# A change to a kernel

A Trainium2 kernel in raw Bass for eight cores. Each change is traced through the code before it is run; then its result is given, and at the end why.

## The inputs

From the reference program:

~~~python
D_MODEL = 1024
BATCH = 1
SEQ = 16384
DEPTH = 1
DEC_BATCH = 32
DEC_SEQ = 1
PAST_LEN = 16384
W_ATT = D_MODEL // 2
HD_ATT = 64
H_ATT = W_ATT // HD_ATT
DILATIONS = ((128, 1), (512, 4), (2048, 16))
MAX_WINDOW = max(w for w, _ in DILATIONS)
Q_BLOCK = 128
N_BUCKETS = 32
MAX_EXACT = N_BUCKETS // 2
BUCKET_MAX_DIST = MAX_WINDOW
W_RET = D_MODEL - W_ATT
H_RET = 4
DK_RET = W_RET // H_RET
DV_RET = W_RET // H_RET
RET_CHUNK = 128
ROPE_BASE = 10000.0
W_MIX = W_ATT + W_RET
D_FF = 4 * D_MODEL
SPLITS = (W_ATT, W_ATT, W_ATT, H_RET * DK_RET, H_RET * DK_RET, H_RET * DV_RET, H_RET * DV_RET)
D_IN = sum(SPLITS)
ALPHA = (2.0 * DEPTH) ** 0.25
BETA = (8.0 * DEPTH) ** -0.25
LN_EPS = 1e-5
GN_EPS = 1e-6
F32 = jnp.float32
def setup_inputs(seed: int = 0) -> dict:
    key = jax.random.key(seed)
    ks = jax.random.split(key, 16)
    nrm = jax.random.normal
    win_buf = min(MAX_WINDOW, PAST_LEN)
    col_scale = np.ones((D_IN,), np.float32)
    offs = np.cumsum((0,) + SPLITS)
    col_scale[offs[2]:offs[3]] = BETA
    col_scale[offs[5]:offs[6]] = BETA
    return {
        'x_prompt': nrm(ks[0], (BATCH, SEQ, D_MODEL), F32),
        'x_sample': nrm(ks[1], (DEC_BATCH, DEC_SEQ, D_MODEL), F32),
        'cache_kv_win': nrm(ks[2], (DEPTH, DEC_BATCH, win_buf, 2, H_ATT, HD_ATT), F32),
        'state_ret': 0.5 * nrm(ks[3], (DEPTH, DEC_BATCH, H_RET, DK_RET, DV_RET), F32),
        'w_in': nrm(ks[4], (DEPTH, D_MODEL, D_IN), F32) * D_MODEL ** -0.5 * jnp.asarray(col_scale),
        'rel_bias': 0.5 * nrm(ks[5], (N_BUCKETS, H_ATT), F32),
        'w_out': nrm(ks[6], (DEPTH, W_MIX, D_MODEL), F32) * W_MIX ** -0.5 * BETA,
        'ln1_g': 1.0 + 0.05 * nrm(ks[7], (DEPTH, D_MODEL), F32),
        'ln1_b': 0.02 * nrm(ks[8], (DEPTH, D_MODEL), F32),
        'w_up': nrm(ks[9], (DEPTH, D_MODEL, D_FF), F32) * D_MODEL ** -0.5,
        'w_down': nrm(ks[10], (DEPTH, D_FF, D_MODEL), F32) * D_FF ** -0.5 * BETA,
        'ln2_g': 1.0 + 0.05 * nrm(ks[11], (DEPTH, D_MODEL), F32),
        'ln2_b': 0.02 * nrm(ks[12], (DEPTH, D_MODEL), F32),
    }
~~~

## The kernel

This version passes the check below. Parts that the changes do not touch are left out, as marked.

~~~python
import math
import numpy as np
import concourse.bass as bass
import concourse.mybir as mybir
from concourse.bass_utils import run_bass_kernel_spmd
F32 = mybir.dt.float32
BF16 = mybir.dt.bfloat16
ALU = mybir.AluOpType
AF = mybir.ActivationFunctionType
AX = mybir.AxisListType
NCORES = 8
NHALO = 42
HJ = (6, 11, 21, 42)
T = 2048
ALPHA = 2.0 ** 0.25
# ... lines 16 to 19 left out
class Count:
    def __init__(self, sem):
        self.sem = sem
        self.n = 0
    def up(self, ins):
        self.n += 1
        ins.then_inc(self.sem, 1)
    def hold(self, e):
        e.wait_ge(self.sem, self.n)
# ... lines 29 to 41 left out
def first_plan():
# ... lines 43 to 64 left out
    samp_units = [("q", NHALO), ("k", NHALO), ("sv", NHALO), ("qr", NHALO), ("kr", NHALO), ("vr", NHALO), ("gate", NHALO)]
    own_units = [[(what, NHALO + 1 + i) for what in ("gate", "vr", "qr", "kr")] for i in range(16)]
    place, act_after, dve_after, bank, before = {}, {}, {}, {}, {}
    na = nd = 0
    last = {}
    for u in sum(halo_units, []) + sum(group_units, []) + samp_units + sum(own_units, []):
        place[u] = len(place)
        second = u[0] in ("qr", "kr", "vr", "gate") and u[1] > NHALO
        bank[u] = 4 + place[u] % 2 if second else 1 + place[u] % 4
        before[u] = last.get(bank[u])
        last[bank[u]] = u
        own_rows = (u[0] == "kT" and u[1] >= 4) or (u[0] == "v" and u[1] >= 16)
        na += u[0] in ("kT", "qT", "q", "v", "vr", "gate")
        nd += u[0] in ("qr", "kr", "k", "sv", "gate") or own_rows
# ... lines 79 to 81 left out
COL = {"q": 0, "qT": 0, "k": 1, "kT": 1, "v": 2, "sv": 2, "qr": 3, "kr": 4, "vr": 5, "gate": 6}
def build():
# ... lines 84 to 90 left out
    xo = din("xo", [T, 1024]).ap()
    xs = din("xs", [128, 1024]).ap()
# ... lines 93 to 118 left out
    y_p = dout("y_p", [T, 1024]).ap()
    y_s = dout("y_s", [4, 1024]).ap()
    kTp = dout("kTp", [512, T]).ap()
    vp = dout("vp", [T, 512]).ap()
# ... lines 123 to 126 left out
    OB = [dscr("OB%d" % i, [T, VROW], F32) for i in range(2)]
    OL = dscr("OL", [T + 128, 512], F32).ap()
    GS = dscr("GS", [T + 128, 512], BF16).ap()
    ATTt = dscr("ATT", [T + 128, 512], BF16)
# ... lines 131 to 141 left out
    def sem(name):
        return nc.alloc_semaphore(name=name)
# ... lines 144 to 174 left out
    KT = az.get(4 * 4096, BF16).rearrange("p (c t) -> p c t", c=4)
    QT = az.get(4 * 2048, BF16).rearrange("p (c r a) -> p c r a", c=4, r=4)
    EB = ay.get(3 * 8 * 256, BF16).rearrange("p (i h q) -> p i h q", i=3, h=8)
# ... lines 178 to 200 left out
    SLOT = [0, 2, 1, 3, 4, 6, 5, 7]
# ... lines 202 to 263 left out
    yacc = [ay.get(1024, F32) for _ in range(2)] + [az.get(1024, F32) for _ in range(5)]
    ln1g_sb, ln1b_sb, ln2g_sb, ln2b_sb = [az.get(1024, F32) for _ in range(4)]
# ... lines 266 to 268 left out
    ot2 = [az.get(512, F32) for _ in range(2)]
# ... lines 270 to 345 left out
    for p in range(NHALO):
# ... lines 347 to 349 left out
        if p in near_at:
            g, q = divmod(near_at.index(p), 4)
# ... lines 352 to 390 left out
    def sp_first(e):
        consts = [(vtab, c_vtab), (kdec, c_kdec), (identf, c_ident), (jflip, c_jflip), (delta, c_delta), (drow, c_drow)]
        def stored(u):
# ... lines 394 to 418 left out
            elif what == "gate":
                e.wait_ge(s_evd, dve_after[u])
                e.dma_start(out=GS[T:T + 128, :], in_=g_s).then_inc(s_sqw, 16)
        cs_in(e, 0)
        for dst, src in consts:
            e.dma_start(out=dst, in_=src).then_inc(s_const, 16)
# ... lines 425 to 553 left out
    def act_read(e, u):
# ... lines 555 to 557 left out
        src = ps[bank[u]]
        e.wait_ge(s_pj, place[u] + 1)
        if what == "kT":
            if u[1] >= 4:
                e.wait_ge(s_evd, dve_after[u])
            ins = e.activation(out=KT[:, u[2], u[1] * 512:(u[1] + 1) * 512], in_=src, func=AF.Copy)
        elif what == "qT":
            ins = e.activation(out=QT[:, u[2], :, (u[1] - 4) * 128:(u[1] - 3) * 128],
                               in_=src.rearrange("p (a r) -> p r a", r=4), func=AF.Copy, scale=0.125)
        elif what == "q":
            e.wait_ge(s_kTo[3], 16 * 4)
            ins = e.activation(out=sq_f, in_=src, func=AF.Copy, scale=0.125)
        elif what == "v":
# ... lines 571 to 576 left out
            ins = e.activation(out=va[:, :, 0:64], in_=src.rearrange("p (h d) -> p h d", h=8), func=AF.Copy)
        elif what == "vr" and u[1] == P_SAMP:
            e.wait_ge(s_kTo[2], 16 * 4)
            ins = e.activation(out=v_f, in_=src, func=AF.Copy)
        elif what == "vr":
# ... lines 582 to 584 left out
            ins = e.activation(out=v_bb[r % 3][:, c0:512], in_=src[:, c0:512], func=AF.Copy)
        else:
            if u[1] >= P_OWN + 1:
                e.wait_ge(s_evd, dve_after["gate", u[1] - 1])
            ins = e.activation(out=th_s if u[1] == P_SAMP else th, in_=src, func=AF.Tanh, scale=0.5)
# ... lines 590 to 596 left out
    def act_first(e, own):
        for what, x in first:
# ... lines 599 to 605 left out
            elif what == "flip":
                e.wait_ge(s_flip, x + 1)
                dst, src = EB[:, x // 8, SLOT[x % 8], :], ps[5][:, 0:256]
                if x < 8:
                    dst = dst.rearrange("p (k r a) -> p k r a", k=2, r=4)
                    src = src.rearrange("p (k a r) -> p k r a", k=2, r=4)
                e.activation(out=dst, in_=src, func=AF.Copy).then_inc(s_eba, 1)
        e.wait_ge(s_vm, 3)
        e.activation(out=mfin[0:1, 3:4], in_=mfin[0:1, 3:4], func=AF.Sqrt).then_inc(s_am, 1)
    def dve_read(e, u):
        what = u[0]
        src = ps[bank[u]]
        if what == "kT" and u[1] >= 4:
# ... lines 619 to 621 left out
            e.tensor_copy(out=k_f4[u[2]], in_=src).then_inc(s_evd, 1)
        elif what == "k":
            e.wait_ge(s_pj, place[u] + 1)
            e.wait_ge(s_kTo[0], 16 * 4)
            e.tensor_copy(out=k_f4[0], in_=src).then_inc(s_evd, 1)
        elif what == "v" and u[1] >= 16:
# ... lines 628 to 631 left out
            e.tensor_copy(out=v_f2[i % 2], in_=src).then_inc(s_evd, 1)
        elif what == "sv":
            e.wait_ge(s_pj, place[u] + 1)
            e.wait_ge(s_vpo[0], 16 * 8)
            e.tensor_copy(out=v_f2[0], in_=src).then_inc(s_evd, 1)
        elif what == "gate":
# ... lines 638 to 642 left out
            e.scalar_tensor_tensor(out=dst, in0=t, scalar=1.0, in1=src, op0=ALU.add, op1=ALU.mult).then_inc(s_evd, 1)
        elif what in ("qr", "kr"):
# ... lines 645 to 652 left out
            psv = src.rearrange("p (h two d) -> p h two d", h=4, two=2)
# ... lines 654 to 661 left out
    def dve_state(e, p):
# ... lines 663 to 670 left out
        for h in range(h0s[p], 4):
            hs = slice(h * 128, (h + 1) * 128)
            if kind == "own":
                ins = e.scalar_tensor_tensor(out=S_f[:, hs], in0=S_f[:, hs], scalar=float(GAM[h] ** 128),
                                             in1=ps[b][:, hs], op0=ALU.mult, op1=ALU.add)
            else:
                ins = e.scalar_tensor_tensor(out=S_f[:, hs], in0=ps[b][:, hs],
                                             scalar=float(GAM[h] ** (128 * (NHALO - 1 - idx))),
                                             in1=S_f[:, hs], op0=ALU.mult, op1=ALU.add)
        ins.then_inc(s_S, 1)
    def dve_first(e, own):
# ... lines 682 to 684 left out
        own.hold(e)
# ... lines 686 to 703 left out
        own.up(e.tensor_reduce(out=mfin[0:8, 0:1], in_=mxn[0:8, 5:12:2], axis=AX.X, op=ALU.max))
        own.up(e.tensor_reduce(out=mfin[0:8, 1:2], in_=mxn[0:8, 4:12:2], axis=AX.X, op=ALU.max))
        own.up(e.tensor_reduce(out=mfin[0:8, 2:3], in_=mxn[0:8, 0:4], axis=AX.X, op=ALU.max))
        own.hold(e)
# ... lines 708 to 711 left out
        own.up(e.tensor_copy(out=mfin[0:1, 5:7], in_=ps[7][0:1, 0:2]))
        own.hold(e)
# ... lines 714 to 717 left out
        own.up(e.tensor_copy(out=negm, in_=ps[6][:, 0:1]))
    def pool_combine(e, u):
# ... lines 720 to 727 left out
        elif what in ("qr", "kr"):
# ... lines 729 to 739 left out
            e.tensor_tensor(out=dv[:, h0:4, 1, :], in0=rv[2], in1=rv[3], op=ALU.add).then_inc(s_rot, 1)
# ... lines 741 to 747 left out
    def pool_first(e, own):
# ... lines 749 to 761 left out
        def squares(u):
            what, g = u
            for c in range(4):
# ... lines 765 to 769 left out
                if what == "kT":
                    src = KT[:, c, g * 512:(g + 1) * 512]
                else:
                    src = QT[:, c, :, (g - 4) * 128:(g - 3) * 128]
                    dst = dst.rearrange("p (r a) -> p r a", r=4)
                e.tensor_tensor(out=dst, in0=src, in1=src, op=ALU.mult).then_inc(s_sqd, 1)
# ... lines 776 to 788 left out
        for what, x in first:
# ... lines 790 to 801 left out
            elif what == "taps":
# ... lines 803 to 807 left out
                for i, dil in enumerate(DILS):
                    src = bass.AP(cache, (b * 2048 + 2048 - 128 * dil) * 1024, [[dil * 1024, 128], [1, 1024]])
                    e.dma_start(out=taps[3 * b + i], in_=src).then_inc(s_taps, 16)
# ... lines 811 to 841 left out
    def sp_sample(e):
        e.wait_ge(s_oret, 1)
        e.dma_start(out=OL[T:T + 128, :], in_=oret_s).then_inc(s_out, 16)
# ... lines 845 to 851 left out
        e.dma_start(out=ATT[T:T + 128, :], in_=att_ns).then_inc(s_out, 16)
        e.wait_ge(s_out, 80)
    def pool_sample(e):
        e.tensor_scalar(out=krot_f, in0=krot_f, scalar1=float(128.0 ** -0.5), scalar2=None, op0=ALU.mult).then_inc(s_krs, 1)
    def dve_sample(e, own):
# ... lines 857 to 871 left out
        for b in range(4):
            for i in range(3):
                k = 3 * b + i
                own.up(e.tensor_tensor(out=prod2[k % 2], in0=taps[k][:, 0:512], in1=qbc[:, b, :], op=ALU.mult))
                own.hold(e)
                e.tensor_reduce(out=Lall[:, i, b * 8:(b + 1) * 8], in_=prod2[k % 2].rearrange("p (h d) -> p h d", h=8),
                                axis=AX.X, op=ALU.add).then_inc(s_lg, 1)
        e.wait_ge(s_qkv32, 48)
        e.wait_ge(s_bs, 1)
        own.up(e.tensor_tensor(out=prod1[S32, :], in0=k32[S32, :], in1=q32[S32, :], op=ALU.mult))
        own.hold(e)
        own.up(e.tensor_reduce(out=sm[S32, 0:1], in_=prod1[S32, :], axis=AX.X, op=ALU.add))
        own.hold(e)
        own.up(e.tensor_scalar(out=Lg[S32, 128:387:129], in0=bs_sb[S32, 128:387:129], scalar1=sm[S32, 0:1], scalar2=None,
                               op0=ALU.add))
        e.wait_ge(s_ltr, 1)
        for i in range(3):
            ts = slice(i * 129, i * 129 + 128)
            own.up(e.tensor_tensor(out=Lg[S32, ts], in0=bs_sb[S32, ts], in1=ps[1][0:32, i * 128:(i + 1) * 128], op=ALU.add))
        own.hold(e)
        own.up(e.tensor_reduce(out=sm[S32, 1:2], in_=Lg[S32], axis=AX.X, op=ALU.max))
        own.hold(e)
        e.tensor_scalar(out=sm[S32, 2:3], in0=sm[S32, 1:2], scalar1=-1.0, scalar2=None, op0=ALU.mult).then_inc(s_mx, 1)
        e.wait_ge(s_krs, 1)
        own.up(e.tensor_tensor(out=prod4[0:4, :], in0=qrot_f[0:4, :], in1=krot_f[0:4, :], op=ALU.mult))
        own.hold(e)
        own.up(e.tensor_reduce(out=qk[0:4, :], in_=prod4[0:4, :].rearrange("p (h d) -> p h d", h=4), axis=AX.X, op=ALU.add))
        own.hold(e)
        own.up(e.tensor_tensor(out=oin[0:4, :].rearrange("p (h d) -> p h d", h=4),
                               in0=v_f[0:4, :].rearrange("p (h d) -> p h d", h=4),
                               in1=qk[0:4, :].unsqueeze(2).broadcast_to([4, 4, 128]), op=ALU.mult))
        e.wait_ge(s_scr, 1)
        e.wait_ge(s_sin, 32)
        own.up(e.tensor_tensor(out=oret_s[0:4, :], in0=ps[3][0:4, :], in1=gam[0:4, :], op=ALU.mult))
        own.hold(e)
        e.tensor_tensor(out=oret_s[0:4, :], in0=oret_s[0:4, :], in1=oin[0:4, :], op=ALU.add).then_inc(s_oret, 1)
        e.wait_ge(s_pp, 1)
        own.up(e.tensor_tensor(out=sm[S32, 4:5], in0=Pp[S32, 128:129], in1=Pp[S32, 257:258], op=ALU.add))
        own.hold(e)
        own.up(e.tensor_tensor(out=sm[S32, 4:5], in0=sm[S32, 4:5], in1=Pp[S32, 386:387], op=ALU.add))
        own.up(e.reciprocal(out=sm[S32, 5:6], in_=sm[S32, 3:4]))
        own.hold(e)
        e.wait_ge(s_ptr, 2)
        for b in range(4):
            hs = slice(b * 8, (b + 1) * 8)
            src = ps[2][:, 0:96].rearrange("p (i m) -> p i m", i=3)[:, :, hs]
            own.up(e.tensor_copy(out=pz_hi[:, :, b, hs], in_=src))
            own.hold(e)
            e.tensor_tensor(out=pz_lo[:, :, b, hs], in0=src, in1=pz_hi[:, :, b, hs], op=ALU.subtract).then_inc(s_pz, 1)
        for b in range(4):
            e.wait_ge(s_skv, b + 1)
            for h in range(4):
                hs = slice(h * 128, (h + 1) * 128)
                ins = e.scalar_tensor_tensor(out=st[:, b * 4 + h, :], in0=st[:, b * 4 + h, :], scalar=float(GAM[h]),
                                             in1=ps[4 + b][:, hs], op0=ALU.mult, op1=ALU.add)
            ins.then_inc(s_snew, 1)
        e.wait_ge(s_spv, 1)
        own.up(e.tensor_tensor(out=prod4[S32, :], in0=ps[0][0:32, :], in1=hmask[S32, :], op=ALU.mult))
        own.hold(e)
        own.up(e.tensor_reduce(out=o32[S32], in_=prod4[S32, :].rearrange("p (h d) -> p d h", h=8), axis=AX.X, op=ALU.add))
        own.hold(e)
        own.up(e.scalar_tensor_tensor(out=o32[S32], in0=v32[S32, :], scalar=sm[S32, 4:5], in1=o32[S32], op0=ALU.mult, op1=ALU.add))
        own.hold(e)
# ... lines 935 to 1021 left out
    def sp_second(e):
# ... lines 1023 to 1056 left out
        for H in range(NH + 1):
            i, r = divmod(H, R)
# ... lines 1059 to 1067 left out
            if r == 2 and own(i):
                e.wait_ge(s_evd, dve_after["gate", P_OWN + i])
# ... lines 1070 to 1078 left out
    def pe_second(e):
# ... lines 1080 to 1143 left out
        for H in range(NH + 1):
            i, r = divmod(H, R)
            if H < NH:
                score(*divmod(H, 2))
# ... lines 1148 to 1150 left out
            if H:
                value(*divmod(H - 1, 2))
# ... lines 1153 to 1160 left out
    def act_second(e):
# ... lines 1162 to 1178 left out
        for H in range(NH):
            i, r = divmod(H, R)
            exps(*divmod(H, 2))
            if r == 0 and own(i - 2):
                out_copy(i - 2)
            if r == 1 and own(i):
                act_read(e, ("gate", P_OWN + i))
# ... lines 1186 to 1191 left out
    def dve_second(e):
        def out(b):
# ... lines 1194 to 1199 left out
                    e.wait_ge(s_obw[b % 2], ob_stored(b // 2))
                e.tensor_copy(out=dst, in_=o).then_inc(s_od, 1)
            else:
                m = b - 32
                e.wait_ge(s_obs, m + 1)
                if m < 2:
                    e.wait_ge(s_obw[b % 2], ob_stored(16))
                else:
                    e.wait_ge(s_at1, m - 1)
                e.tensor_tensor(out=dst, in0=ob_in[m % 2][0].rearrange("p (two x) -> p two x", two=2), in1=o,
                                op=ALU.add).then_inc(s_od, 1)
                e.wait_ge(s_od, b + 1)
                e.reciprocal(out=rden[m % 2], in_=ob_st[b % 2].rearrange("p (h d) -> p h d", h=8)[:, :, 64]).then_inc(s_rd, 1)
        def weights(b, half):
            hsl = slice(half * 1024, (half + 1) * 1024)
            e.wait_ge(s_exp, 2 * b + half + 1)
            if b >= 2:
                e.wait_ge(s_pv, 2 * (b - 2) + half + 1)
            e.tensor_tensor(out=PTm[b % 2][:, hsl], in0=Pexp[b % 2][:, hsl],
                            in1=EB[:, blocks[b][0], half * 4:(half + 1) * 4, :].rearrange("p h q -> p (h q)"),
                            op=ALU.mult).then_inc(s_ptm, 1)
        def q_decayed(i):
            e.wait_ge(s_kqT, i + 1)
            if i >= 2:
                e.wait_ge(s_ro, i - 1)
            if i == 0:
                e.wait_ge(s_const2, 32)
            e.tensor_tensor(out=gT2[i % 2][:, 0:512], in0=kqT[:, 0:512], in1=qdec, op=ALU.mult).then_inc(s_qd, 1)
        def scores_decayed(i):
            e.wait_ge(s_sc, i + 1)
            if i:
                e.wait_ge(s_ro, i)
            e.tensor_tensor(out=sT_b, in0=ps[7], in1=dmt, op=ALU.mult).then_inc(s_sT, 1)
        for H in range(NH + 1):
            i, r = divmod(H, R)
            if r == 0 and own(i - 1):
                dve_read(e, ("kr", P_OWN + i - 1))
            if r == 2 and own(i):
                dve_read(e, ("gate", P_OWN + i))
            if r == 2 and own(i - 2):
                dve_state(e, P_OWN + i - 2)
            if r == 3 and own(i - 1):
                q_decayed(i - 1)
            if r == 4 and own(i - 1):
                scores_decayed(i - 1)
            if H < NH:
                weights(*divmod(H, 2))
            if r == 3 and own(i):
                dve_read(e, ("qr", P_OWN + i))
            if H % 2 == 0 and H:
                out(H // 2 - 1)
    def pool_second(e):
        def load_x(i):
            if i >= 3:
                e.wait_ge(s_pj, place["kr", P_OWN + i - 3] + 1)
            e.dma_start(out=xown[i % 3].rearrange("p c t -> p (c t)"), in_=xt[NHALO + i]).then_inc(s_xo[i % 3], 16)
        load_x(0)
        load_x(1)
        for H in range(NH + 1):
            i, r = divmod(H, R)
            if r == 0 and own(i):
                if i + 2 < 16:
                    load_x(i + 2)
                if 2 <= i < 10:
                    c = i - 2
                    e.dma_start(out=w_out_sb[:, c, :], in_=w_out[c * 128:(c + 1) * 128, :]).then_inc(s_wo, 16)
            if r == 0 and own(i - 1):
                pool_combine(e, ("kr", P_OWN + i - 1))
            if r == 4 and own(i):
                pool_combine(e, ("qr", P_OWN + i))
            if H >= 64 and H % 2 == 0 and H < NH:
                m = H // 2 - 32
                e.wait_ge(s_obi[m % 2], 32 * (m // 2 + 1))
                e.tensor_tensor(out=ob_in[m % 2][0], in0=ob_in[m % 2][0], in1=ob_in[m % 2][1], op=ALU.add).then_inc(s_obs, 1)
            if H >= 66 and H % 2 == 0:
                n = H // 2 - 33
                e.wait_ge(s_rd, n + 1)
                if n >= 2:
                    e.wait_ge(s_attw[n % 2], 16 * (n // 2))
                e.tensor_tensor(out=att_st[n % 2].rearrange("p (h d) -> p h d", h=8),
# ... lines 1280 to 1285 stand in the diff
    s_ot, s_at, s_xf = s_attw, s_olw, s_obw + s_obi
    OT0, AT0, XF0 = 128, 128, (ob_stored(16), ob_stored(16), 256, 256)
    s_gt = [sem("gate_in%d" % i) for i in range(2)]
    s_gvar = sem("group_var")
    s_gsd = sem("group_sd")
    s_gn = sem("group_normed")
    s_yrb = sem("gated")
    s_ytr = sem("gated_transposed")
    s_yT = sem("gated_T_copied")
    s_mix = sem("mixed")
    s_rr = sem("residual_summed")
# ... lines 1297 to 1302 stand in the diff
    s_up = sem("up_projected")
    s_ups = sem("sample_up_projected")
    s_rel = sem("relu_done")
    s_rels = sem("sample_relu_done")
    s_hT = sem("squared")
    s_hTs = sem("sample_squared")
    s_dn = sem("down_projected")
    s_dns = sem("sample_down_projected")
    s_yad = sem("y_added")
    s_yads = sem("sample_y_added")
    s_nrm = sem("y_normed")
    s_aff = sem("y_affine")
    s_y = [sem("y_stored%d" % i) for i in range(7)]
    def bank_use(g, kind, k):
        return g * 40 + (k if kind == "up" else 32 + k)
    def bank_freed(e, use):
        if use < 4:
            return
        g, k = divmod(use - 4, 40)
        if k < 32:
            e.wait_ge(s_rel, g * 32 + k + 1)
# ... lines 1324 to 1356 stand in the diff
        for dst, src in ((ln1g_sb, ln1g), (ln1b_sb, ln1b), (ln2g_sb, ln2g), (ln2b_sb, ln2b)):
            e.dma_start(out=dst, in_=bass.AP(src, 0, [[0, 128], [1, 1024]])).then_inc(s_lnp, 16)
        tile_in(2)
        x_in(2)
        for q in range(3, 7):
            tile_in(q)
            if q < 6:
                x_in(q)
        for g in range(4):
            for t in range(4):
                if 7 + 4 * g + t < NQ:
                    tile_in(7 + 4 * g + t)
                if 6 + 4 * g + t < NQ:
                    x_in(6 + 4 * g + t)
        for i in range(7):
            e.wait_ge(s_y[i], 16 * len([q for q in range(NQ) if q % 7 == i]))
    def pe_output(e):
        def gated(q):
            e.wait_ge(s_yrb, q + 1)
            if q:
                e.wait_ge(s_yT, q)
            e.wait_ge(s_at[q % 2], AT0 + 16 * (q // 2 + 1))
            for c in range(4):
                e.transpose(psb[6][:, c * 128:(c + 1) * 128], att_t2[q % 2][:, c * 128:(c + 1) * 128], identb)
            for h in range(4):
                ins = e.transpose(psb[6][:, 512 + h * 128:640 + h * 128], yrb2[q % 2][:, h * 128:(h + 1) * 128], identb)
# ... lines 1383 to 1390 stand in the diff
                if q >= 2:
                    e.wait_ge(s_rr, 2 * (q - 2) + half + 1)
                if q >= 5:
                    e.wait_ge(s_rr, 2 * (q - 1) + half + 1)
                for c in range(8):
                    ins = e.matmul(ps[b], lhsT=gT2[q % 2][:, c * 128:(c + 1) * 128], rhs=w_out_sb[:, c, nsl],
                                   start=c == 0, stop=c == 7)
                ins.then_inc(s_mix, 1)
        def x1_transposes(q):
            e.wait_ge(s_x1b, q + 1)
            if q:
# ... lines 1402 to 1414 stand in the diff
                    e.wait_ge(s_wup[rk % 4], 16 * (rk // 4 + 1))
                use = bank_use(g, "up", k)
                bank_freed(e, use)
                if use == 0:
                    e.wait_ge(s_rr, 8)
# ... lines 1420 to 1437 stand in the diff
                ins.then_inc(s_dns, 1)
        def down(rd):
            g, t = divmod(rd, 4)
            e.wait_ge(s_hT, 32 * (g + 1))
            for half in range(2):
                use = bank_use(g, "down", 2 * t + half)
                bank_freed(e, use)
                for c in range(32):
                    ins = e.matmul(ps[use % 4], lhsT=hT[:, c, t * 128:(t + 1) * 128],
                                   rhs=wdn[:, c, half * 512:(half + 1) * 512], start=c == 0, stop=c == 31)
# ... lines 1448 to 1473 stand in the diff
            e.wait_ge(s_gvar, q + 1)
            e.activation(out=gst[:, 32:36], in_=gst[:, 32:36], func=AF.Sqrt).then_inc(s_gsd, 1)
        def gated_T(q):
            e.wait_ge(s_ytr, q + 1)
            if q >= 2:
                e.wait_ge(s_mix, 2 * (q - 1))
            e.activation(out=gT2[q % 2], in_=psb[6], func=AF.Copy).then_inc(s_yT, 1)
        def ln_sd(which, q):
            k = ln_no[which, q]
            e.wait_ge(s_var, k + 1)
            e.activation(out=stats[:, 14:15], in_=stats[:, 14:15], func=AF.Sqrt).then_inc(s_sd, 1)
        def x1_bf16(q):
            e.wait_ge(s_ln, q + 1)
            if q:
                e.wait_ge(s_x1t, q)
# ... lines 1489 to 1507 stand in the diff
                e.wait_ge(s_up, hk + 1)
# ... lines 1509 to 1550 stand in the diff
                own.up(e.bn_stats(out=gst[:, h * 6:h * 6 + 6], in_=o[:, h * 128:(h + 1) * 128]))
            own.hold(e)
            for h in range(4):
# ... lines 1554 to 1559 stand in the diff
            own.up(e.scalar_tensor_tensor(out=gst[:, 36:40], in0=gst[:, 24:32:2], scalar=-1.0, in1=gst[:, 32:36],
                                          op0=ALU.mult, op1=ALU.mult))
            own.hold(e)
            for h in range(4):
                hs = slice(h * 128, (h + 1) * 128)
# ... lines 1565 to 1571 stand in the diff
            own.hold(e)
# ... lines 1573 to 1578 stand in the diff
            own.up(e.scalar_tensor_tensor(out=stats[:, 15:16], in0=stats[:, 12:13], scalar=-1.0, in1=stats[:, 14:15],
                                          op0=ALU.mult, op1=ALU.mult))
            own.hold(e)
            return e.tensor_scalar(out=src, in0=src, scalar1=stats[:, 14:15], scalar2=stats[:, 15:16], op0=ALU.mult, op1=ALU.add)
        def ln1(q):
            e.wait_ge(s_xf[q % 4], XF0[q % 4] + 16 * (q // 4 + 1))
            for half in range(2):
                nsl = slice(half * 512, (half + 1) * 512)
                e.wait_ge(s_mix, 2 * q + half + 1)
# ... lines 1588 to 1610 stand in the diff
                e.wait_ge(s_dn, n)
# ... lines 1612 to 1638 stand in the diff
            e.wait_ge(s_gn, q + 1)
            e.wait_ge(s_gt[sl], 16 * (q // 2 + 1))
            if q >= 2:
                e.wait_ge(s_ytr, q - 1)
            e.tensor_tensor(out=yrb2[sl], in0=ot2[sl], in1=gt2[sl], op=ALU.mult).then_inc(s_yrb, 1)
        def up(g):
            for k in range(32):
                hk = 32 * g + k
                e.wait_ge(s_rel, hk + 1)
                if g:
                    e.wait_ge(s_dn, 8 * g)
# ... lines 1650 to 1683 stand in the diff
            sp_first(e)
            barrier(e, 1)
            sp_sample_loads(e)
            sp_sample(e)
            barrier(e, 2)
            sp_second(e)
            barrier(e, 3)
            sp_output(e)
        @block.tensor
        def _(e):
            pe_first(e)
            barrier(e, 1)
            pe_sample(e)
            barrier(e, 2)
            pe_second(e)
            barrier(e, 3)
            pe_output(e)
        @block.scalar
        def _(e):
            own = Count(c_act)
            act_first(e, own)
            barrier(e, 1)
            act_sample(e)
            barrier(e, 2)
            act_second(e)
            barrier(e, 3)
            act_output(e)
        @block.vector
        def _(e):
            own = Count(c_dve)
            dve_first(e, own)
            barrier(e, 1)
            dve_sample(e, own)
            barrier(e, 2)
            dve_second(e)
            barrier(e, 3)
            dve_output(e, own)
        @block.gpsimd
        def _(e):
            own = Count(c_pool)
            pool_first(e, own)
            barrier(e, 1)
            pool_sample(e)
            barrier(e, 2)
            pool_second(e)
            barrier(e, 3)
            pool_output(e, own)
    return nc
def _t5_bucket(dist):
    dist = np.asarray(dist)
    d_f = np.maximum(dist, 1).astype(np.float32)
    large = 16 + (np.log(d_f / np.float32(16)) / np.float32(math.log(2048 / 16)) * np.float32(16)).astype(np.int32)
    large = np.minimum(large, 31)
    return np.where(dist < 16, dist, large)
def _constants(core):
    c = {}
    c["c_ident"] = np.eye(128, dtype=np.float32)
    c["c_jflip"] = np.ascontiguousarray(np.eye(128, dtype=np.float32)[::-1])
    half = 64
    inv_freq = (np.float32(1.0) / (np.float32(10000.0) ** np.linspace(0.0, 1.0, half, dtype=np.float32))).astype(np.float32)
    cs = np.zeros((NHALO + 17, 128, 2, 64), np.float32)
    for ti in range(NHALO + 17):
        if ti < NHALO + 16:
            pos = (core * T - NHALO * 128 + ti * 128 + np.arange(128)).astype(np.float32)
        else:
            pos = np.full(128, 16384, np.float32)
        ang = (pos[:, None] * inv_freq[None, :]).astype(np.float32)
        cs[ti, :, 0, :] = np.cos(ang)
        cs[ti, :, 1, :] = np.sin(ang)
    c["c_cs"] = cs.reshape((NHALO + 17) * 128, 128)
    vt = np.ones((128, 33), np.float32)
    if core == 0:
        vt[:, 0:16] = 0.0
    c["c_vtab"] = vt
    lg = np.log(np.array(GAM, np.float64))
    kk = np.arange(128)[:, None]
    qq = np.arange(128)[None, :]
    dmt = np.zeros((128, 4, 128), np.float64)
    qdec = np.zeros((128, 4, 128), np.float64)
    kdec = np.zeros((128, 4, 128), np.float64)
# ... lines 1764 to 1805 left out
def kernel(x_prompt, x_sample, cache_kv_win, state_ret, w_in, rel_bias, w_out,
# ... lines 1807 to 1814 left out
    for c in range(NCORES):
        m = {}
        m["xo"] = xp[c * T:(c + 1) * T]
        xh_ = np.zeros((NHALO * 128, 1024), np.float32)
        lo = c * T - NHALO * 128
        if c > 0:
            xh_[max(0, -lo):] = xp[max(lo, 0):c * T]
        xs = np.zeros((128, 1024), np.float32)
        xs[0:4] = x_sample[c * 4:(c + 1) * 4, 0]
        m["xs"] = xs
        rows = np.concatenate([xh_, m["xo"], xs], axis=0)
# ... lines 1826 to 1841 left out
    y_prompt = np.concatenate([R[c]["y_p"] for c in range(NCORES)], axis=0)[None]
    y_sample = np.concatenate([R[c]["y_s"] for c in range(NCORES)], axis=0)[:, None, :]
    kv_win_prompt = np.stack([R[7]["kTp"].T.reshape(2048, 8, 64), R[7]["vp"].reshape(2048, 8, 64)], axis=1)[None, None]
# ... lines 1845 to 1850 left out
~~~

## The check

Each version is built for the chip and then run in the instruction-level simulator with its race detector on. The run must end, and the outputs must be finite and agree with the reference within bounds. A version can fail by a data race, a semaphore race, a deadlock, NaN or inf, wrong values, a read of memory that it has not written, or a refusal by the build. The simulator fills memory that was never written with NaN and refuses most reads of bytes that still belong to an earlier tile. The race detector takes semaphore waits and drains, with what follows from them, as order. Queue order serves between TensorE's matmuls and transposes, except in the row-tile case below; on another engine it does not order a compute instruction's write after an earlier compute instruction's read, whatever the distance. It also counts as data races, when nothing orders them, two engines on one PSUM bank and 32-partition quadrant, reads included; two matmuls from different row tiles of one tiling mode into one bank and quadrant; and two Pool instructions in which different Q7 cores both read or both write the same 16 partitions, the cores being counted from each operand's start partition. A wait on an engine's compute instruction covers its earlier compute instructions. Most reads of SBUF or PSUM bytes last written under another tensor's name are refused, padding included.

## Change 1, to the kernel above

~~~diff
--- before.py
+++ after.py
@@ -1280,6 +1280,11 @@
                                 in0=ob_st[n % 2].rearrange("p (h d) -> p h d", h=8)[:, :, 0:64],
                                 in1=rden[n % 2].unsqueeze(2).broadcast_to([128, 8, 64]), op=ALU.mult).then_inc(s_at1, 1)
     NQ = 17
+    SMP = 16
+    def brought(rd):
+        return [4 + rd] if rd < 11 else [15, SMP] if rd == 11 else []
+    def finished(q):
+        return q + 1 if q < 12 else 13 if q == SMP else q + 2
     s_wd = sem("w_down_in")
     s_wup = [sem("wup_in%d" % i) for i in range(4)]
     s_lnp = sem("ln_params_in")
@@ -1297,6 +1302,7 @@
     s_var = sem("ln_var")
     s_sd = sem("ln_sd")
     s_ln = sem("ln1_done")
+    s_ln0 = sem("ln1_normed")
     s_x1b = sem("x1_bf16")
     s_x1t = sem("x1_transposed")
     s_x1T = sem("x1T_copied")
@@ -1324,33 +1330,32 @@
         else:
             e.wait_ge(s_yad, g * 8 + k - 32 + 1)
     ln_no = {}
-    for q in range(5):
+    for q in range(4):
         ln_no[1, q] = len(ln_no)
     for rd in range(16):
-        if 5 + rd < NQ:
-            ln_no[1, 5 + rd] = len(ln_no)
-        if rd == 0:
-            ln_no[2, 0] = len(ln_no)
-        ln_no[2, 1 + rd] = len(ln_no)
+        for a in brought(rd):
+            ln_no[1, a] = len(ln_no)
+        if rd == 12:
+            ln_no[2, SMP] = len(ln_no)
+        ln_no[2, rd] = len(ln_no)
     def mix_banks(q):
         return (0, 1) if q in (1, 3) else (4, 5)
     def sp_output(e):
         def tile_in(q):
-            sl, ti = q % 2, q - 1
+            sl = q % 2
             if q >= 2:
                 e.wait_ge(s_yrb, q - 1)
                 e.wait_ge(s_ytr, q - 1)
-            grow = ti * 128 if q else T
+            grow = q * 128 if q < SMP else T
             e.dma_start(out=ot2[sl], in_=OL[grow:grow + 128, :]).then_inc(s_ot[sl], 16)
             e.dma_start(out=att_t2[sl], in_=ATT[grow:grow + 128, :]).then_inc(s_at[sl], 16)
             e.dma_start(out=gt2[sl], in_=GS[grow:grow + 128, :]).then_inc(s_gt[sl], 16)
         def x_in(q):
-            ti = q - 1
             if q >= 7:
                 e.wait_ge(s_y[q % 7], 16 * (q // 7))
             if q >= 4:
                 e.wait_ge(s_rr, 2 * (q - 3))
-            e.dma_start(out=yacc[q % 7], in_=xo[ti * 128:(ti + 1) * 128, :] if q else xs).then_inc(s_xf[q % 4], 16)
+            e.dma_start(out=yacc[q % 7], in_=xo[q * 128:(q + 1) * 128, :] if q < SMP else xs).then_inc(s_xf[q % 4], 16)
         for q in range(2):
             tile_in(q)
             x_in(q)
@@ -1383,8 +1388,6 @@
             ins.then_inc(s_ytr, 1)
         def mix(q):
             e.wait_ge(s_yT, q + 1)
-            if q == 5:
-                e.wait_ge(s_rels, 1)
             for half in range(2):
                 nsl = slice(half * 512, (half + 1) * 512)
                 b = mix_banks(q)[half]
@@ -1402,13 +1405,13 @@
                 e.wait_ge(s_x1T, q)
             for c in range(8):
                 cs = slice(c * 128, (c + 1) * 128)
-                if q:
+                if q < SMP:
                     ins = e.transpose(psb[7][:, cs], x1b[:, cs], identb)
                 else:
                     ins = e.transpose(psb[7][:, c * 4:(c + 1) * 4], x1b[0:4, cs], identb[0:4, 0:4])
             ins.then_inc(s_x1t, 1)
         def up(g):
-            e.wait_ge(s_x1T, 5 + 4 * g)
+            e.wait_ge(s_x1T, 4 + 4 * g if g < 3 else NQ)
             for k in range(32):
                 rk = (32 * g + k) // 2
                 if k % 2 == 0:
@@ -1420,18 +1423,16 @@
                 for c in range(8):
                     ins = e.matmul(ps[use % 4], lhsT=wup[rk % 4][:, k % 2, c, :], rhs=x1T[:, c, :], start=c == 0, stop=c == 7)
                 ins.then_inc(s_up, 1)
-                if g == 0:
+                if g == 3:
                     if k == 0:
-                        e.wait_ge(s_rr, 10)
+                        e.wait_ge(s_rr, 2 * NQ)
                     for c in range(8):
                         ins = e.matmul(ps[5][:, k * 4:(k + 1) * 4], lhsT=wup[rk % 4][:, k % 2, c, :], rhs=x1T_s[:, c, :],
                                        start=c == 0, stop=c == 7)
                     ins.then_inc(s_ups, 1)
         def down_sample():
             e.wait_ge(s_hTs, 1)
-            e.wait_ge(s_wd, 128)
             for half in range(2):
-                e.wait_ge(s_rr, 11 + half)
                 for c in range(32):
                     ins = e.matmul(ps[4 + half][0:4, :], lhsT=hT_s[:, c * 4:(c + 1) * 4],
                                    rhs=wdn[:, c, half * 512:(half + 1) * 512], start=c == 0, stop=c == 31)
@@ -1448,26 +1449,25 @@
                 ins.then_inc(s_dn, 1)
         gated(0)
         e.wait_ge(s_wo, 128)
-        for q in range(5):
+        for q in range(4):
             mix(q)
             gated(q + 1)
             if q:
                 x1_transposes(q - 1)
-        x1_transposes(4)
+        x1_transposes(3)
         for rd in range(16):
-            a = 5 + rd
             if rd % 4 == 0:
                 up(rd // 4)
-            if a < NQ:
-                if a == 6:
-                    e.wait_ge(s_yads, 2)
+            for a in brought(rd):
                 mix(a)
-            if a + 1 < NQ:
-                gated(a + 1)
+                if a + 1 < NQ:
+                    gated(a + 1)
             if rd == 0:
+                e.wait_ge(s_wd, 128)
+            if rd == 12:
                 down_sample()
             down(rd)
-            if a < NQ:
+            for a in brought(rd):
                 x1_transposes(a)
     def act_output(e):
         def group_sd(q):
@@ -1489,19 +1489,19 @@
             e.activation(out=x1b, in_=yacc[q % 7], func=AF.Copy).then_inc(s_x1b, 1)
         def x1_T(q):
             e.wait_ge(s_x1t, q + 1)
-            if q == 0:
+            if q == SMP:
                 ins = e.activation(out=x1T_s.rearrange("p c t -> p (c t)"), in_=psb[7][:, 0:32], func=AF.Copy)
             else:
-                t = (q - 1) % 4
+                t = q % 4
                 ins = e.activation(out=x1T[:, :, t * 128:(t + 1) * 128], in_=psb[7].rearrange("p (c t) -> p c t", c=8),
                                    func=AF.Copy)
             ins.then_inc(s_x1T, 1)
         def y_out(q):
-            e.wait_ge(s_aff, q + 1)
-            if q:
-                e.dma_start(out=y_p[(q - 1) * 128:q * 128, :], in_=yacc[q % 7]).then_inc(s_y[q % 7], 16)
+            e.wait_ge(s_aff, finished(q))
+            if q < SMP:
+                e.dma_start(out=y_p[q * 128:(q + 1) * 128, :], in_=yacc[q % 7]).then_inc(s_y[q % 7], 16)
             else:
-                e.dma_start(out=y_s, in_=yacc[0][0:4, :]).then_inc(s_y[0], 16)
+                e.dma_start(out=y_s, in_=yacc[q % 7][0:4, :]).then_inc(s_y[q % 7], 16)
         def up(g):
             for k in range(32):
                 hk = 32 * g + k
@@ -1509,42 +1509,46 @@
                 if hk >= 2:
                     e.wait_ge(s_hT, hk - 1)
                 e.activation(out=relu_t[hk % 2], in_=ps[bank_use(g, "up", k) % 4], func=AF.Relu).then_inc(s_rel, 1)
-            if g == 0:
+            if g == 3:
                 e.wait_ge(s_ups, 32)
                 e.activation(out=relu_s, in_=ps[5][:, 0:128], func=AF.Relu).then_inc(s_rels, 1)
         group_sd(0)
         group_sd(1)
         gated_T(0)
-        for q in range(5):
+        for q in range(4):
             gated_T(q + 1)
             if q:
                 x1_T(q - 1)
             ln_sd(1, q)
+            group_sd(q + 2)
             x1_bf16(q)
-            group_sd(q + 2)
-        x1_T(4)
+        x1_T(3)
         for rd in range(16):
-            a = 5 + rd
-            if rd:
-                y_out(rd - 1)
+            if rd >= 2:
+                y_out(rd - 2)
             if rd % 4 == 0:
                 up(rd // 4)
-            if a + 1 < NQ:
-                gated_T(a + 1)
-            if a < NQ:
+            for a in brought(rd):
+                if a + 1 < NQ:
+                    gated_T(a + 1)
                 ln_sd(1, a)
-                x1_bf16(a)
-            if a + 2 < NQ:
-                group_sd(a + 2)
-            if rd == 0:
-                ln_sd(2, 0)
-            ln_sd(2, 1 + rd)
-            if a < NQ:
+                if a + 2 < NQ:
+                    group_sd(a + 2)
+                if a < SMP:
+                    x1_bf16(a)
+            if rd == 12:
+                ln_sd(2, SMP)
+            ln_sd(2, rd)
+            for a in brought(rd):
+                if a == SMP:
+                    x1_bf16(a)
                 x1_T(a)
+            if rd == 14:
+                y_out(SMP)
+        y_out(14)
         y_out(15)
-        y_out(16)
     def dve_output(e, own):
-        def group_norm(q):
+        def group_stats(q):
             o = ot2[q % 2]
             e.wait_ge(s_ot[q % 2], OT0 + 16 * (q // 2 + 1))
             for h in range(4):
@@ -1554,6 +1558,8 @@
                 own.up(e.bn_aggr(out=gst[:, 24 + 2 * h:26 + 2 * h], in_=gst[:, h * 6:h * 6 + 6]))
             own.hold(e)
             e.tensor_scalar(out=gst[:, 32:36], in0=gst[:, 25:33:2], scalar1=1e-6, scalar2=4.0, op0=ALU.add, op1=ALU.mult).then_inc(s_gvar, 1)
+        def group_norm(q):
+            o = ot2[q % 2]
             e.wait_ge(s_gsd, q + 1)
             own.up(e.reciprocal(out=gst[:, 32:36], in_=gst[:, 32:36]))
             own.hold(e)
@@ -1565,7 +1571,7 @@
                 ins = e.tensor_scalar(out=o[:, hs], in0=o[:, hs], scalar1=gst[:, 32 + h:33 + h],
                                       scalar2=gst[:, 36 + h:37 + h], op0=ALU.mult, op1=ALU.add)
             ins.then_inc(s_gn, 1)
-        def layer_norm(which, q):
+        def layer_stats(q):
             src = yacc[q % 7]
             own.up(e.bn_stats(out=stats[:, 0:6], in_=src[:, 0:512]))
             own.up(e.bn_stats(out=stats[:, 6:12], in_=src[:, 512:1024]))
@@ -1573,6 +1579,8 @@
             own.up(e.bn_aggr(out=stats[:, 12:14], in_=stats[:, 0:12]))
             own.hold(e)
             e.tensor_scalar(out=stats[:, 14:15], in0=stats[:, 13:14], scalar1=1e-5, scalar2=None, op0=ALU.add).then_inc(s_var, 1)
+        def layer_norm(which, q):
+            src = yacc[q % 7]
             e.wait_ge(s_sd, ln_no[which, q] + 1)
             own.up(e.reciprocal(out=stats[:, 14:15], in_=stats[:, 14:15]))
             own.hold(e)
@@ -1588,23 +1596,34 @@
                 e.scalar_tensor_tensor(out=yacc[q % 7][:, nsl], in0=yacc[q % 7][:, nsl], scalar=float(ALPHA),
                                        in1=ps[mix_banks(q)[half]], op0=ALU.mult, op1=ALU.add).then_inc(s_rr, 1)
             e.wait_ge(s_rr, 2 * q + 2)
-            own.up(layer_norm(1, q))
-            if q == 0:
-                e.wait_ge(s_lnp, 64)
-            own.hold(e)
-            own.up(e.tensor_tensor(out=yacc[q % 7], in0=yacc[q % 7], in1=ln1g_sb, op=ALU.mult))
-            own.hold(e)
-            e.tensor_tensor(out=yacc[q % 7], in0=yacc[q % 7], in1=ln1b_sb, op=ALU.add).then_inc(s_ln, 1)
+            layer_stats(q)
+            if q + 2 < NQ:
+                group_stats(q + 2)
+            if q < 4:
+                layer_norm(1, q).then_inc(s_ln0, 1)
+            else:
+                own.up(layer_norm(1, q))
+            if q + 2 < NQ:
+                group_norm(q + 2)
+            if q >= 4:
+                if q == 4:
+                    e.wait_ge(s_ln, 4)
+                own.hold(e)
+                own.up(e.tensor_tensor(out=yacc[q % 7], in0=yacc[q % 7], in1=ln1g_sb, op=ALU.mult))
+                own.hold(e)
+                e.tensor_tensor(out=yacc[q % 7], in0=yacc[q % 7], in1=ln1b_sb, op=ALU.add).then_inc(s_ln, 1)
         def ln2_sample():
+            y = yacc[SMP % 7][0:4, :]
             for half in range(2):
                 nsl = slice(half * 512, (half + 1) * 512)
                 e.wait_ge(s_dns, half + 1)
-                e.scalar_tensor_tensor(out=yacc[0][0:4, nsl], in0=yacc[0][0:4, nsl], scalar=float(ALPHA),
+                e.scalar_tensor_tensor(out=y[:, nsl], in0=y[:, nsl], scalar=float(ALPHA),
                                        in1=ps[4 + half][0:4, :], op0=ALU.mult, op1=ALU.add).then_inc(s_yads, 1)
             e.wait_ge(s_yads, 2)
-            layer_norm(2, 0).then_inc(s_nrm, 1)
+            layer_stats(SMP)
+            layer_norm(2, SMP).then_inc(s_nrm, 1)
         def ln2(q):
-            g, t = divmod(q - 1, 4)
+            g, t = divmod(q, 4)
             for half in range(2):
                 nsl = slice(half * 512, (half + 1) * 512)
                 n = 8 * g + 2 * t + half + 1
@@ -1612,27 +1631,25 @@
                 e.scalar_tensor_tensor(out=yacc[q % 7][:, nsl], in0=yacc[q % 7][:, nsl], scalar=float(ALPHA),
                                        in1=ps[bank_use(g, "down", 2 * t + half) % 4], op0=ALU.mult, op1=ALU.add).then_inc(s_yad, 1)
             e.wait_ge(s_yad, n)
+            layer_stats(q)
             layer_norm(2, q).then_inc(s_nrm, 1)
-        group_norm(0)
-        group_norm(1)
-        for q in range(5):
+        for q in range(2):
+            group_stats(q)
+            group_norm(q)
+        for q in range(4):
             ln1(q)
-            group_norm(q + 2)
         for rd in range(16):
-            a = 5 + rd
-            if a < NQ:
+            for a in brought(rd):
                 ln1(a)
-            if a + 2 < NQ:
-                group_norm(a + 2)
-            if rd == 0:
+            if rd == 12:
                 ln2_sample()
-            ln2(1 + rd)
+            ln2(rd)
     def pool_output(e, own):
         def ring(k):
             if k >= 4:
                 e.wait_ge(s_up, 2 * (k - 3))
-                if k <= 19:
-                    e.wait_ge(s_ups, 2 * (k - 3))
+                if k >= 52:
+                    e.wait_ge(s_ups, 2 * (k - 51))
             e.dma_start(out=wup[k % 4].rearrange("p k c f -> p (k c f)"), in_=w_up[k % 16]).then_inc(s_wup[k % 4], 16)
         def gate(q):
             sl = q % 2
@@ -1650,34 +1667,41 @@
                 e.tensor_tensor(out=hT[:, k, :], in0=relu_t[hk % 2], in1=relu_t[hk % 2], op=ALU.mult).then_inc(s_hT, 1)
                 if k % 2 and hk // 2 + 4 < 64:
                     ring(hk // 2 + 4)
-            if g == 0:
+            if g == 3:
                 e.wait_ge(s_rels, 1)
                 e.tensor_tensor(out=hT_s, in0=relu_s, in1=relu_s, op=ALU.mult).then_inc(s_hTs, 1)
         def affine(q):
-            e.wait_ge(s_nrm, q + 1)
+            e.wait_ge(s_nrm, finished(q))
             own.up(e.tensor_tensor(out=yacc[q % 7], in0=yacc[q % 7], in1=ln2g_sb, op=ALU.mult))
             own.hold(e)
             e.tensor_tensor(out=yacc[q % 7], in0=yacc[q % 7], in1=ln2b_sb, op=ALU.add).then_inc(s_aff, 1)
+        def affine1(q):
+            if q == 0:
+                e.wait_ge(s_lnp, 64)
+            e.wait_ge(s_ln0, q + 1)
+            own.up(e.tensor_tensor(out=yacc[q % 7], in0=yacc[q % 7], in1=ln1g_sb, op=ALU.mult))
+            own.hold(e)
+            e.tensor_tensor(out=yacc[q % 7], in0=yacc[q % 7], in1=ln1b_sb, op=ALU.add).then_inc(s_ln, 1)
         gate(0)
         gate(1)
         for k in range(4):
             ring(k)
-        for q in range(5):
+        for q in range(4):
+            affine1(q)
             gate(q + 2)
-            for b in ((0, 1), (2, 3), (4, 5), (6,), (7,))[q]:
+            for b in (2 * q, 2 * q + 1):
                 e.dma_start(out=wdn[:, 4 * b:4 * b + 4, :].rearrange("p c n -> p (c n)"), in_=w_down[b]).then_inc(s_wd, 16)
-        e.wait_ge(s_lnp, 64)
         for rd in range(16):
-            a = 5 + rd
             if rd % 4 == 0:
                 up(rd // 4)
-            if rd >= 1:
-                affine(rd)
-            if a + 2 < NQ:
-                gate(a + 2)
-            if rd == 0:
-                affine(0)
-        affine(16)
+            if rd == 13:
+                affine(SMP)
+            if rd:
+                affine(rd - 1)
+            for a in brought(rd):
+                if a + 2 < NQ:
+                    gate(a + 2)
+        affine(15)
     with nc.Block() as block:
         @block.sync
         def _(e):
~~~

### Trace

1. Hunks in order.
 - New helpers `brought`/`finished`, `SMP = 16`. The sample tile moves from index 0 to 16, slot `yacc[2]`.
 - New semaphore `s_ln0`.
 - `ln_no` renumbered. `tile_in`/`x_in` rows shift by one tile.
 - PE: `mix` loses its `s_rels` wait; the sample up moves to g=3 on `ps[5]`; `down_sample` moves to rd 12 and loses its `s_rr` and `s_wd` waits; the `s_wd` wait moves to rd 0.
 - ACT: orders change, and `y_out` trails by two rounds.
 - DVE: norms split into stats and norm; the ln1 affine for q<4 goes to Pool.
 - Pool: `affine1`, `wdn` loads two per q, the `ring` bound and the affine order change.

2. Counts for `brought`: rd 0..10 give 4..14, rd 11 gives 15 and 16. `up(g)` waits `s_x1T` 4, 8, 12, 17. Tiles 4..7 come in rd 0..3 and 15, 16 in rd 11, so each target is reached before `up`. Could `x1_T(4)` overwrite x1T under `up(0)`? It waits `s_x1t`, incremented by a PE transpose issued after `up(0)`; that wait covers the earlier matmuls.

3. `ln_no`: 0..3, then per round the ln1 tiles, at rd 12 (2,16), then (2,rd). DVE runs `ln1(a)`, `ln2_sample`, `ln2(rd)`; ACT runs `ln_sd(1,a)`, `ln_sd(2,SMP)`, `ln_sd(2,rd)`. At rd 11 both give (1,15), (1,16), (2,11). The orders agree.

4. `finished`: `s_nrm` reaches 12 after `ln2(11)`, 13 after the sample, 14 after `ln2(12)`, 17 after `ln2(15)`. Pool's `s_aff`: `affine(11)` at rd 12 gives 12, `affine(SMP)` at rd 13 gives 13, `affine(12)` 14, `affine(15)` 17. `finished(12)=14` and `finished(16)=13` fit both. ACT outputs 0..12, SMP at the end of rd 14, 13 in rd 15, then 14 and 15: all 17.

5. Slots. `x_in(7)` needs `s_y[0]>=16`; `y_out(0)` is issued by ACT in rd 2, and tile 7 is used in rd 3. `x_in(16)` needs `s_y[2]>=32`, that is `y_out(2)` and `y_out(9)`; the latter goes out at the start of ACT rd 11, before `ln_sd(1,15)`. `affine(9)` is in Pool rd 10. The store uses `s_y[q % 7]`, which matches SP's final count.

6. Early-phase deadlock? DVE `ln1(0)` now needs `group_stats(2)` before `layer_norm`. `tile_in(2)` waits `s_yrb>=1` and `s_ytr>=1`, met by `gate(0)` and `gated(0)`. ACT issues `gated_T(1)`, `ln_sd(1,0)`, `group_sd(2)`, `x1_bf16(0)`; the first needs only `gate(1)`, `mix(0)`, `gated(1)`. DVE then gets `s_sd`, increments `s_ln0`, Pool runs `affine1(0)`, and `x1_bf16(0)` proceeds. `group_sd(2)` stands before the bf16 copy, as DVE's `s_gvar` does before its norms. For q=3, `tile_in(5)` needs `gate(3)`, issued in Pool's q=1 trip, and `gated(3)`, in PE's q=2 trip. No cycle.

7. A middle trip, rd 3: PE `mix(7)`, `gated(8)`, `down(3)`, `x1_transposes(7)`. `gate(8)` was in Pool rd 2, after DVE's `group_norm(8)` in `ln1(6)`. `ln1(7)` needs `tile_in(9)`, queued behind `x_in(7)`, whose store is from rd 2. At rd 4 Pool does `up(1)` before `affine(3)`; ACT's preceding `y_out(2)` needs `affine(2)`, Pool rd 3. This runs on.

8. rd 11: PE `mix(15)`, `gated(16)`, `mix(16)`, `down(11)`, then both transposes. `mix(16)` waits `s_rr>=31` and 32, from the STTs of `ln1(15)`. `x1_bf16(16)` waits `s_x1t>=16`, incremented only after `down(11)`; ACT defers it past `ln_sd(2,11)`, so the ring that an earlier place would make is absent.

9. Is `s_ln` incremented by two engines in any order? Pool gives 1..4, DVE 5..17. `if q == 4: e.wait_ge(s_ln, 4)` precedes DVE's first increment, so the values are ordered. That wait also orders DVE's later writes to `yacc[0..3]` after Pool's, and, through Pool's `s_lnp` 64, covers DVE's reads of `ln1g_sb`/`ln1b_sb`. Pool's ln2 reads follow the same wait.

10. `gst` and `stats` on DVE: queue order does not serve a write after a read here. `group_norm`'s last tensor_scalars read `gst[32:40]` and increment only `s_gn`. The next `group_stats` does counted bn_stats, holds, then writes `gst[32:36]`; that hold covers earlier DVE instructions. bn_stats' own columns 0..23 were last read by a held bn_aggr. In `layer_stats`, the hold after bn_stats likewise precedes the writes to `stats[12:15]`. Between `layer_stats` and `layer_norm` only `gst` and `ot2` are touched.

11. PSUM. The Trainium skill's PSUM page makes two engines on one bank and quadrant an error. `ps[5]`: sample up at g=3 follows `e.wait_ge(s_rr, 2 * NQ)`, 34 increments, so every `mix` result is read. No `mix` follows. `down_sample` waits `s_hTs`, which follows `s_rels`, hence the relu's read; `ps[4]` is covered by the same 34. The removed `s_rels`, `s_yads` and `s_rr` waits have no remaining case. Banks 0 and 1 keep `s_rr>=8`: tiles 0..3 exactly, with 1 and 3 the users.

12. `mix(4)` waits `s_rr` 5 and 6, tile 2, the last user of banks 4 and 5; `mix(5)` waits 9 and 10, tile 4.

13. `ring`: chunk k replaces k-4, read by sample matmuls when k>=52. Needed `s_ups` = 2*(k-4-48+1) = 2*(k-51). k=52 gives 2, k=63 gives 24, below 32, and PE reaches these without the new chunk. At k=51 the replaced chunk 47 belongs to g=2.

14. `wdn`: q 0..3 load b 0..7, 128 in all; PE waits 128 before `down(0)` and `down_sample` comes later. The loads hang only on `affine1(q)` and `gate(q+2)`, both reached in step 6.

15. Sample yacc: `ln2_sample` writes rows 0..3 of `yacc[2]` after `s_dns`, which follows the transposes and so ACT's read. `affine(SMP)` touches all rows, written earlier by `x_in(16)` and `ln1`. The transpose `psb[7][:, c*4:...]` fills 32 columns, as `x1_T` reads.

16. Does one more semaphore fit? Most allocations are left out, so the count cannot be formed.

17. Weighing: no fault found. The riskiest new access is Pool's write of `yacc[0..3]` in `affine1`, shared with DVE; `s_ln0` before it and DVE's wait for `s_ln` 4 close it. The forecast is a pass.

Verdict before the run: it passes the check (chance of passing: 88 in 100).

### Result

The version passed the check. It also gave the right result on a Trainium2 chip.

## Why change 1 passed

A near version deadlocked:

~~~text
DeadlockException: Deadlock detected!
simulate(): machine quiescent with 5 timeline(s) still parked — deadlock:
  Core 0: ACT waits for PL, PL waits for ACT.
  Core 0: ACT is stuck at I-10822 (EventSemaphore, just before kernel.py:1502): y_affine (Sem246) is 3 and must be >= 4. PL I-15186 (TensorTensor, kernel.py:1676) would add 1, but comes 131 instructions after I-15055, where PL is stuck; 13 more instructions would add to it.
[cut]
~~~

From that version to this one:

~~~diff
--- before.py
+++ after.py
@@ -1525,6 +1525,6 @@
         x1_T(3)
         for rd in range(16):
-            if rd:
-                y_out(rd - 1)
+            if rd >= 2:
+                y_out(rd - 2)
             if rd % 4 == 0:
                 up(rd // 4)
@@ -1546,4 +1546,5 @@
             if rd == 14:
                 y_out(SMP)
+        y_out(14)
         y_out(15)
     def dve_output(e, own):
~~~

The easiest place to break was ACT's store of finished tiles at a round where `up` runs. Pool calls `up(rd // 4)` before `affine(rd - 1)`, and each Pool step of `up` needs ACT's relu through `e.wait_ge(s_rel, hk + 1)`. ACT calls `y_out` before its own `up`, and `y_out` waits `e.wait_ge(s_aff, finished(q))`.

In the near version, ACT called `y_out(rd - 1)`. At rd 4 that is `y_out(3)`, which needs `s_aff` 4. Pool had finished `affine(0)` to `affine(2)`, so the count was 3, as the message says, and `affine(3)` stood behind `up(1)`. Pool's place is likely the wait for relu 33, which ACT issues only after `y_out(3)`. The 14 missing affines match the named TensorTensor plus "13 more".

Here `y_out(rd - 2)` asks at rd 4 for 3, given by Pool in rd 3. At rd 8 and rd 12 it asks for 7 and 11, given in rd 7 and rd 11. The added `y_out(14)` keeps the stores at 17.

The old kernel also had `y_out(rd - 1)`, but its index was one ahead: `ln2(1 + rd)` and `affine(rd)` had finished index 3 by rd 3. The rule comes from the code's order and waits.

The trace in hindsight. The forecast was right. Step 7 decided it: it set Pool's `up(1)` before `affine(3)` against ACT's `y_out(2)`, which needs only rd 3. It did this at rd 4 alone.

Step 8 is false in "the ring that an earlier place would make is absent". `down(11)` and `x1_transposes(15)` need nothing from `ln_sd(2, 11)`; `s_x1b` 16 and `s_x1T` 15 come earlier. An earlier `x1_bf16(16)` would only stall ACT (not run).

Step 17 named `affine1` as riskiest, not this wait. Step 16 rested on left-out allocations; the build settles that the semaphores fit.

To carry over. When tiles are renumbered against rounds, recheck each trailing store: at every round where two engines feed each other, the count that one waits for must be given before the other engine's step that needs what the first issues only after that wait.
